# A change to a kernel

A Trainium2 kernel in Tile for eight cores. Each change is traced through the code before it is run; then its result is given, and at the end why.

## The inputs

From the reference program:

~~~python
D_MODEL = 1024
BATCH = 1
SEQ = 1024
DEPTH = 1
CHUNK = 64
BLOCK_Q = 128
SB_HEADS = 8
SB_HEAD_DIM = 64
SB_WIDTH = SB_HEADS * SB_HEAD_DIM
DIFF_HEADS = 4
DIFF_HEAD_DIM = 64
DIFF_WIDTH = DIFF_HEADS * 2 * DIFF_HEAD_DIM
REL_BUCKETS = 32
REL_MAX_DIST = 128
D_FF = 4 * D_MODEL
N_BRANCHES = 2
IN_COLS = 3 * SB_WIDTH + 3 * DIFF_WIDTH + N_BRANCHES * D_MODEL
NORM_EPS = 1e-6
kernel_name = "hybrid_stickbreak_diffattn_block"
_drawn_inputs = setup_float32
def setup_float32(seed: int = 0) -> dict:
    key = jax.random.key(0)
    ks = jax.random.split(key, 20)
    f32 = jnp.float32
    def w(k, shape, fan_in):
        return jax.random.normal(k, shape, f32) * (fan_in ** -0.5)
    def gain(k, shape):
        return 1.0 + 0.02 * jax.random.normal(k, shape, f32)
    return {
        "x": jax.random.normal(ks[0], (BATCH, SEQ, D_MODEL), f32),
        "w_in": w(ks[1], (DEPTH, D_MODEL, IN_COLS), D_MODEL),
        "w_sb_out": w(ks[2], (DEPTH, SB_WIDTH, D_MODEL), SB_WIDTH),
        "w_diff_out": w(ks[3], (DEPTH, DIFF_WIDTH, D_MODEL), DIFF_WIDTH),
        "w_o": w(ks[4], (DEPTH, D_MODEL, D_MODEL), D_MODEL),
        "lambda_q1": 0.1 * jax.random.normal(ks[5], (DEPTH, DIFF_HEAD_DIM), f32),
        "lambda_k1": 0.1 * jax.random.normal(ks[6], (DEPTH, DIFF_HEAD_DIM), f32),
        "lambda_q2": 0.1 * jax.random.normal(ks[7], (DEPTH, DIFF_HEAD_DIM), f32),
        "lambda_k2": 0.1 * jax.random.normal(ks[8], (DEPTH, DIFF_HEAD_DIM), f32),
        "w_subln": gain(ks[9], (DEPTH, 2 * DIFF_HEAD_DIM)),
        "rel_bias": 0.5 * jax.random.normal(ks[10], (REL_BUCKETS, DIFF_HEADS), f32),
        "g_pre_mix": gain(ks[11], (DEPTH, D_MODEL)),
        "g_post_mix": gain(ks[12], (DEPTH, D_MODEL)),
        "g_pre_mlp": gain(ks[13], (DEPTH, D_MODEL)),
        "g_post_mlp": gain(ks[14], (DEPTH, D_MODEL)),
        "w_up": w(ks[15], (DEPTH, D_MODEL, D_FF), D_MODEL),
        "w_down": w(ks[16], (DEPTH, D_FF, D_MODEL), D_FF),
    }
def setup_float32(seed=0):
    import zlib
    import numpy as np
    out = dict(_drawn_inputs(seed))
    spreads = {}
    factors = {'lambda_q1': 64.0,
     'w_subln': 4.401,
     'g_post_mix': 10.551,
     'g_pre_mlp': 12.679,
     'g_post_mlp': 18.233}
    for name, (base, spread) in spreads.items():
        noise = np.random.default_rng([zlib.crc32(name.encode()), seed]).standard_normal(out[name].shape)
        drawn = base * np.exp(spread * noise) if base else spread * noise
        out[name] = __import__('jax').numpy.asarray(drawn.astype(out[name].dtype))
    for name, factor in factors.items():
        out[name] = (out[name] * factor).astype(out[name].dtype)
    return out
def setup_inputs():
    return {k: jnp.asarray(v).astype(jnp.bfloat16) for k, v in setup_float32(0).items()}
~~~

## The kernel

This version passes the check below.

~~~python
import contextlib
import concourse.bass as bass
import concourse.tile as tile
from concourse import mybir
from concourse.libnrt import PhysicalAddress
from concourse.replica_groups import get_dma_mask_from_physical, logical_to_physical_core_id
F32 = mybir.dt.float32
BF = mybir.dt.bfloat16
AF = mybir.ActivationFunctionType
OP = mybir.AluOpType
AX = mybir.AxisListType
POOL = mybir.EngineType.Pool
ALL = [list(range(8))]
EPS = 1e-6
STARTS = [0, 1, 2, 3, 4, 5, 6, 7, 8, 12, 16, 23, 32, 46, 64, 91]
def input_shard_spec():
    return {
        "x": (None, ("core_a", "core_b", "hbm"), None),
        "rel_bias": (None, ("core_a", "core_b")),
        "w_up": (None, None, "hbm"),
        "w_down": (None, "hbm", None),
    }
def route(arm, rank):
    phys = logical_to_physical_core_id(int(arm.logical) - int(arm.logical) % 8 + rank)
    pa = PhysicalAddress.from_phys(phys)
    mask = get_dma_mask_from_physical(arm.pa.phys, phys)
    return dict(pid=pa.pnc, routing_id=pa.rid, dma_engine_mask=mask), bin(mask).count("1")
def kernel(tc, ins, outs):
    nc = tc.nc
    out = outs[0]
    x = ins["x"]
    w_in = ins["w_in"]
    pe, act, dve, pool = nc.tensor, nc.scalar, nc.vector, nc.gpsimd
    act.preload_act_table_set("natural_log_exp_and_others")
    st = contextlib.ExitStack()
    with st:
        cst = st.enter_context(tc.sbuf_pool(name="cst", bufs=1))
        sm = st.enter_context(tc.sbuf_pool(name="sm", bufs=2))
        early = contextlib.ExitStack()
        wk = early.enter_context(tc.sbuf_pool(name="wk", bufs=2))
        ps = st.enter_context(tc.psum_pool(name="ps", bufs=1))
        dram = st.enter_context(tc.tile_pool(name="dram", bufs=1, space=bass.MemoryType.DRAM))
        def bank(shape, dt, name):
            return ps.tile(shape, dt, name=name, tag="bank", bufs=7)
        ident = cst.tile([128, 128], BF, name="ident")
        pool.memset(ident[:], 1.0)
        pool.affine_select(ident[:], ident[:], pattern=[[1, 128]], compare_op=OP.is_equal, fill=0.0, base=0, channel_multiplier=-1)
        identf = cst.tile([128, 128], F32, name="identf")
        onesf = cst.tile([128, 128], F32, name="onesf")
        dve.memset(onesf[:], 1.0)
        epsc = cst.tile([128, 1], F32, name="epsc")
        dve.memset(epsc[:], EPS)
        xown = cst.tile([128, 1024], BF, name="xown")
        nc.sync.dma_start(out=xown[:], in_=x[0, :, :])
        gcol = cst.tile([17, 128], BF, name="gcol")
        nc.sync.dma_start(out=gcol[0:8, :], in_=ins["g_pre_mix"][0, :].rearrange("(k p) -> k p", p=128))
        nc.sync.dma_start(out=gcol[8:16, :], in_=ins["g_pre_mlp"][0, :].rearrange("(k p) -> k p", p=128))
        nc.sync.dma_start(out=gcol[16:17, :], in_=ins["w_subln"][0:1, :])
        pid = nc.partition_id()
        wA = cst.tile([128, 8, 128], BF, name="wA")
        wB = cst.tile([128, 8, 128], BF, name="wB")
        wV = cst.tile([128, 8, 128], BF, name="wV")
        def wcols(off, n):
            return w_in[0, :, bass.ds(off, n)].rearrange("(k p) n -> p k n", p=128)
        nc.sync.dma_start(out=wA[:, :, 0:64], in_=wcols(pid * 64, 64))
        nc.sync.dma_start(out=wA[:, :, 64:128], in_=wcols(pid * 64 + 1536, 64))
        nc.sync.dma_start(out=wB[:, :, 0:64], in_=wcols(pid * 64 + 512, 64))
        nc.sync.dma_start(out=wB[:, :, 64:128], in_=wcols(pid * 64 + 2048, 64))
        tab0 = cst.tile([1, 32], BF, name="tab0")
        nc.sync.dma_start(out=tab0[:], in_=ins["rel_bias"][:, 0:1].rearrange("b o -> o b"))
        wsb = cst.tile([128, 4, 1024], BF, name="wsb")
        wG = cst.tile([128, 8, 2048], BF, name="wG", tag="wG")
        wdf = cst.tile([128, 4, 1024], BF, name="wdf")
        wo = cst.tile([128, 8, 1024], BF, name="wo")
        wup = cst.tile([128, 8, 2048], BF, name="wup")
        gpostB = cst.tile([128, 1024], BF, name="gpostB")
        gpmB = cst.tile([128, 1024], BF, name="gpmB")
        lams = []
        for n in ("lambda_q1", "lambda_k1", "lambda_q2", "lambda_k2"):
            lt = cst.tile([128, 64], BF, name="l_" + n)
            lams.append((lt, ins[n][0:1, :].to_broadcast([128, 64])))
        queue = []
        paced = []
        def sync_dep(a, b):
            tc.add_manual_dep(a.ins, b.ins.name, mybir.DependencyInfo(mybir.DependencyClass.Sync, mybir.DependencyReason.DATA), reason="pace")
        def pload(dst, src, first=None):
            d = nc.sync.dma_start(out=dst, in_=src)
            if first is not None:
                sync_dep(d, first)
            if paced:
                tc.add_manual_dep(d.ins, paced[-1].ins.name, mybir.DependencyInfo(mybir.DependencyClass.NoSync, mybir.DependencyReason.DATA), reason="order")
            if len(paced) >= 3:
                sync_dep(d, paced[-3])
            paced.append(d)
            return d
        def load_rest(first):
            pload(wV[:, :, 0:64], wcols(pid * 64 + 1024, 64), first)
            pload(wV[:, :, 64:128], wcols(pid * 64 + 2560, 64))
            for k in range(8):
                pload(wG[:, k, :], w_in[0, 128 * k:128 * k + 128, 3072:5120])
            for k in range(2):
                pload(wsb[:, 2 * k:2 * k + 2, :], ins["w_sb_out"][0, 256 * k:256 * k + 256, :].rearrange("(k p) n -> p k n", p=128))
            for lt, src in lams:
                pload(lt[:], src)
            for k in range(2):
                pload(wdf[:, 2 * k:2 * k + 2, :], ins["w_diff_out"][0, 256 * k:256 * k + 256, :].rearrange("(k p) n -> p k n", p=128))
            for k in range(4):
                pload(wo[:, 2 * k:2 * k + 2, :], ins["w_o"][0, 256 * k:256 * k + 256, :].rearrange("(k p) n -> p k n", p=128))
            pload(gpostB[:], ins["g_post_mix"][0:1, :].to_broadcast([128, 1024]))
            for k in range(2):
                pload(wup[:, k, :], ins["w_up"][0, 128 * k:128 * k + 128, :])
        ntri = cst.tile([128, 128], BF, name="ntri")
        pool.memset(ntri[:], -1.0)
        pool.affine_select(ntri[:], ntri[:], pattern=[[-1, 128]], compare_op=OP.is_ge, fill=0.0, base=0, channel_multiplier=1)
        nones = cst.tile([128, 128], BF, name="nones")
        pool.memset(nones[:], -1.0)
        cap = cst.tile([128, 128], BF, name="cap")
        pool.memset(cap[:], 3.0e38)
        pool.affine_select(cap[:], cap[:], pattern=[[1, 128]], compare_op=OP.is_gt, fill=0.0, base=0, channel_multiplier=-1)
        hTs = [cst.tile([128, 8, 4, 128], BF, name="hT%d" % i, tag="hT%d" % i) for i in range(2)]
        zb = cst.tile([128, 512], BF, name="zb")
        dve.memset(zb[:], 0.0)
        def warm(n):
            wb = bank([128, 512], F32, "wb")
            for _ in range(n):
                pe.matmul(wb[:], lhsT=zb[:, 0:128], rhs=zb[:], start=True, stop=True)
        qTs = cst.tile([128, 1024], BF, name="qTs")
        qTd = cst.tile([128, 1024], BF, name="qTd")
        dve.memset(qTs[64:128, :], 0.0)
        dve.memset(qTd[0:64, :], 0.0)
        kT = cst.tile([128, 1024], BF, name="kT")
        V = cst.tile([128, 3, 8, 64], BF, name="V")
        lcum = cst.tile([128, 1024], BF, name="lcum")
        dve.memset(lcum[:], 0.0)
        yps = ps.tile([128, 8, 64], F32, name="yps", tag="acc", bufs=1)
        def rms_rstd(ss, scale, name, bias=None, w=1):
            r = sm.tile([128, w], F32, name=name)
            act.activation(r[:], ss, AF.Ln, scale=scale, bias=epsc[:] if bias is None else bias)
            act.activation(r[:], r[:], AF.Exp, scale=-0.5)
            return r
        PEe, ACTe, DVEe = (mybir.EngineType.PE, mybir.EngineType.Activation, mybir.EngineType.DVE)
        order = contextlib.ExitStack()
        order.enter_context(tc.manual_schedule(engines={PEe, ACTe, DVEe}))
        dve.tensor_copy(identf[:], ident[:])
        ss = sm.tile([128, 1], F32, name="ss")
        warm(5)
        junk = wk.tile([128, 1024], BF, name="P", bufs=3)
        act.activation(junk[:], xown[:], AF.Square, accum_out=ss[:])
        r = rms_rstd(ss[:], 1.0 / 1024, "rstd")
        pt = [bank([128, n, 128], BF, "pt") for n in (4, 4)]
        gps = bank([128, 32], BF, "gps")
        for k in range(8):
            pe.transpose(pt[k // 4][:, k % 4, :], xown[:, 128 * k:128 * k + 128], ident[:])
            if k == 2:
                pe.transpose(gps[:, 0:17], gcol[:], ident[0:17, 0:17])
        gT = cst.tile([128, 17], BF, name="gT")
        dve.tensor_copy(gT[:], gps[:, 0:17])
        gTf = cst.tile([128, 16], F32, name="gTf")
        dve.tensor_copy(gTf[:], gps[:, 0:16])
        subw = cst.tile([128, 1], F32, name="subw")
        xg = cst.tile([128, 8, 128], BF, name="xg")
        dve.tensor_tensor(xg[:, 0:4, :], pt[0][:], gT[:, 0:4].unsqueeze(2).to_broadcast([128, 4, 128]), OP.mult)
        for k in range(4, 8):
            act.activation(xg[:, k, :], pt[1][:, k - 4, :], AF.Copy, scale=gTf[:, k:k + 1])
        rall = cst.tile([128, 8, 132], F32, name="rall")
        pay = cst.tile([128, 132], F32, name="pay")
        dve.memset(pay[:, 128:132], 0.0)
        hown = cst.tile([128, 8, 128], BF, name="hown")
        with tc.collective(replica_groups=ALL, shared_outs=[hTs[0][:], hTs[1][:], rall[:]], sems=3, stream="h") as cc:
            incs = []
            for i in range(2):
                incs.append(cc.remote_dma_broadcast_einops(hTs[i][:].rearrange("p r k c -> p r (k c)"), xg[:, 4 * i:4 * i + 4, :].rearrange("p k c -> p (k c)"), remote_sem=cc.sems[i], repeat="R p f -> S p R f"))
            sem2 = cc.sems[2]
            dg = cst.tile([128, 128], F32, name="dg")
            dve.tensor_scalar(dg[:], identf[:], r[:], None, OP.mult)
            prs = bank([128, 128], F32, "prs")
            pe.matmul(prs[:], lhsT=onesf[:], rhs=dg[:], start=True, stop=True)
            warm(14)
            dve.tensor_copy(pay[:, 0:128], prs[:])
            dve.tensor_copy(pay[:, 128:129], r[:])
            inc2 = cc.remote_dma_broadcast_einops(rall[:], pay[:], remote_sem=sem2, repeat="R p f -> S p R f")
            dve.tensor_tensor(hown[:], xg[:], pay[:, 0:128].unsqueeze(1).to_broadcast([128, 8, 128]), OP.mult)
            dve.tensor_scalar(subw[:], gT[:, 16:17], 0.8, None, OP.mult)
            tab = cst.tile([1, 32], F32, name="tab")
            tabf = cst.tile([1, 32], F32, name="tabf")
            dve.tensor_copy(tabf[:], tab0[:])
            dve.tensor_scalar(tab[:], tabf[:], tabf[0:1, 15:16], None, OP.subtract)
            gvec = cst.tile([1, 384], BF, name="gvec")
            dve.memset(gvec[:], 0.0)
            for b in range(16):
                lo = STARTS[b]
                hi = STARTS[b + 1] - 1 if b < 15 else 255
                if b < 15:
                    dve.tensor_copy(gvec[0:1, 255 - hi:255 - lo + 1], tab[0:1, b:b + 1].to_broadcast([1, hi - lo + 1]))
                lo2, hi2 = max(lo, 1), min(hi, 63)
                if hi2 >= lo2:
                    dve.tensor_copy(gvec[0:1, 255 + lo2:255 + hi2 + 1], tab[0:1, 16 + b:17 + b].to_broadcast([1, hi2 - lo2 + 1]))
            gd = dram.tile([1, 384], BF, name="gd")
            nc.gpsimd.dma_start(out=gd[:], in_=gvec[:])
            brev = cst.tile([128, 256], BF, name="brev")
            gap = gd[:]
            nc.gpsimd.dma_start(out=brev[:], in_=bass.AP(gap.tensor, gap.offset, [[1, 128], [1, 256]]))
            pool.memset(brev[64:128, 192:256], -1.0e30)
            jrev = cst.tile([128, 128], BF, name="jrev")
            pool.memset(jrev[:], 1.0)
            pool.affine_select(jrev[:], jrev[:], pattern=[[1, 128]], compare_op=OP.is_equal, fill=0.0, base=-127, channel_multiplier=1)
            for i in range(2):
                cc.wait_inc(cc.sems[i], incs[i], acquire=[hTs[i][:]])
            cc.wait_inc(sem2, inc2, acquire=[rall[:]])
        last = {}
        PRI = {
            ('qk', 0): 0.18, ('v', 0): 0.34, ('g', 0): 0.97, ('qk', 1): 0.16, ('v', 1): 0.09, ('g', 1): 1.2,
            ('qk', 2): 0.16, ('v', 2): 0.09, ('g', 2): 1.04, ('qk', 3): 0.16, ('v', 3): 0.31, ('g', 3): 1.91,
            ('df', 0): 0.64, ('sb', 0, 0): 0.26, ('sb', 0, 1): 0.52, ('df', 1): 0.62, ('sb', 1, 0): -0.24, ('sb', 1, 1): 0.14,
            ('df', 2): 0.71, ('sb', 2, 0): 0.07, ('sb', 2, 1): 0.34, ('df', 3): 0.63, ('sb', 3, 0): 0.04, ('sb', 3, 1): 0.02,
            ('df', 4): 0.19, ('sb', 4, 0): 2.66, ('sb', 4, 1): 0.04, ('df', 5): 0.29, ('sb', 5, 0): -0.29, ('sb', 5, 1): 0.01,
            ('df', 6): 0.28, ('sb', 6, 0): 0.93, ('sb', 6, 1): 0.04, ('df', 7): 0.3, ('sb', 7, 0): 1.79, ('sb', 7, 1): -0.01,
            'lam': 1.26, 'so': 0.86, 'vx': 2.82, 'm': 0.38, 'lc': -0.0,
        }
        ALLOW = {"bank": 7, "sb": 6, "df": 3}
        FREE = {"pe": 0.0, "act": 0.0, "dve": 0.0}
        slots = {r: [0.0] * n for r, n in ALLOW.items()}
        done = {}
        units = []
        last = {}
        def op(eng, cost, need=(), alloc=None, free=None, sets=(), lat=0.25):
            return dict(eng=eng, cost=cost, need=need, alloc=alloc or {}, free=free or {}, sets=sets, lat=lat)
        def add(name, gen, t=0.0):
            units.append([PRI.get(name, 0.0), gen, next(gen), t])
        def run_units():
            while units:
                best = None
                for u in units:
                    o = u[2]
                    if any(k not in done for k in o["need"]) or any(len(slots[r]) < n for r, n in o["alloc"].items()):
                        continue
                    t = max([u[3], FREE.get(o["eng"], 0.0)] + [done[k] for k in o["need"]])
                    for r, n in o["alloc"].items():
                        t = max(t, sorted(slots[r])[n - 1])
                    key = t + u[0]
                    if best is None or key < best[0]:
                        best = (key, t, u)
                assert best is not None, [u[2] for u in units]
                _, t, u = best
                o = u[2]
                for r, n in o["alloc"].items():
                    slots[r] = sorted(slots[r])[n:]
                end = t + o["cost"]
                if o["eng"] in FREE:
                    FREE[o["eng"]] = end
                for r, n in o["free"].items():
                    slots[r] += [end + 0.2] * n
                for k in o["sets"]:
                    done[k] = end + o["lat"]
                try:
                    u[2] = next(u[1])
                    u[3] = end + (0.08 if u[2]["eng"] == o["eng"] else o["lat"])
                except StopIteration:
                    units.remove(u)
        PC = 0.0005
        def AC(n):
            return 0.07 + 0.00083 * n
        def DC(n):
            return 0.08 + 0.00104 * n
        def u_qk(p):
            c0 = 256 * p
            for i in range(4):
                half = i // 2
                yield op("pe", 1024 * PC, alloc={"bank": 1} if i == 0 else None, need=[("h", half)])
                if i == 0:
                    pab = bank([128, 512], F32, "pab")
                wt, cc0 = (wB, 256) if i % 2 else (wA, 0)
                for k in range(4):
                    last.setdefault("pe", pe.matmul(pab[:, cc0:cc0 + 256], lhsT=wt[:, 4 * half + k, :], rhs=hTs[half][:, 2 * p:2 * p + 2, k, :], start=(i == 0 and k == 0), stop=(half == 1 and k == 3), skip_group_check=True))
            pq = pab[:, 0:256].rearrange("p (t c) -> p t c", t=2)
            pk = pab[:, 256:512].rearrange("p (t c) -> p t c", t=2)
            rs = rall[:, 2 * p:2 * p + 2, 0:128]
            def v2(tile_, lo):
                return tile_[lo:lo + 64, c0:c0 + 256].rearrange("p (t c) -> p t c", t=2)
            yield op("dve", DC(256), sets=[("q", 2 * p), ("q", 2 * p + 1)])
            dve.scalar_tensor_tensor(v2(qTs, 0), pq[0:64], 0.125, rs[0:64], OP.mult, OP.mult)
            yield op("dve", DC(256), sets=[("k", 2 * p), ("k", 2 * p + 1)])
            dve.tensor_tensor(kT[:, c0:c0 + 256].rearrange("p (t c) -> p t c", t=2), pk, rs, OP.mult)
            yield op("dve", DC(256), sets=[("qd", 2 * p), ("qd", 2 * p + 1)], free={"bank": 1})
            dve.scalar_tensor_tensor(v2(qTd, 64), pq[64:128], 0.125, rs[64:128], OP.mult, OP.mult)
        def u_v(p):
            for i in range(4):
                half, u = i // 2, i % 2
                yield op("pe", 512 * PC, alloc={"bank": 1} if i == 0 else None, need=[("wV",), ("h", half)])
                if i == 0:
                    pv = bank([128, 2, 128], F32, "pv")
                for k in range(4):
                    pe.matmul(pv[:, u, :], lhsT=hTs[half][:, 2 * p + u, k, :], rhs=wV[:, 4 * half + k, :], start=(i == 0 and k == 0), stop=(half == 1 and k == 3), skip_group_check=True)
            for u in range(2):
                t = 2 * p + u
                yield op("act", AC(128), sets=[("v", t)], free={"bank": 1} if u else None)
                act.activation(V[:, 0:2, t, :], pv[:, u, :].rearrange("p (a d) -> p a d", a=2), AF.Copy, scale=rall[:, t, 128:129])
        def u_vx():
            yield op("none", 4.0, need=[("v", t) for t in range(8)], sets=[("vd",)])
            with tc.collective(replica_groups=ALL, shared_outs=[V[:, 2]], sems=1, stream="v") as cc:
                (sem,) = cc.sems
                for arm in tc.SwitchCoreId([POOL], n=128):
                    to, n = route(arm, (int(arm.logical) % 8) ^ 1)
                    cc.remote_dma(V[:, 2], V[:, 1], remote_sem=sem, **to)
                cc.wait_inc(sem, 16, acquire=[V[:, 2]])
        def u_lcum(j, c, L, lo, hi):
            n = hi - lo
            need = [("o1", j, c)] + ([("lc", j + 1, c)] if j < 4 * c + 3 else [])
            yield op("dve", 0.07 + 0.00055 * n, need=need, sets=[("lc", j, c)])
            dve.tensor_tensor(lcum[:, lo:hi], lcum[:, lo:hi], L[:, :n], OP.add)
        def u_stick(j, c):
            lo, hi = max(128 * j, 512 * c), 512 * c + 512
            n = hi - lo
            qn = [("q", t) for t in range(lo // 128, hi // 128)]
            yield op("pe", n * PC, need=[("k", j)] + qn, alloc={"bank": 1, "sb": 1})
            z = bank([128, 512], F32, "z")
            pe.matmul(z[:, :n], lhsT=kT[:, 128 * j:128 * j + 128], rhs=qTs[:, lo:hi], start=True, stop=True)
            yield op("act", AC(n))
            e = wk.tile([128, 512], F32, name="e", bufs=6)
            act.activation(e[:, :n], z[:, :n], AF.Exp)
            yield op("act", AC(n), sets=[("ln", j, c)])
            last["ln"] = act.activation(e[:, :n], e[:, :n], AF.Ln, bias=1.0)
            yield op("dve", DC(n))
            L = wk.tile([128, 512], BF, name="L", bufs=6)
            dve.scalar_tensor_tensor(L[:, :n], z[:, :n], 20.0, e[:, :n], OP.max, OP.min)
            diag = lo == 128 * j
            if diag:
                yield op("dve", 0.14)
                dve.tensor_tensor(L[:, 0:128], L[:, 0:128], cap[:], OP.min)
            yield op("pe", n * PC)
            pe.matmul(z[:, :n], lhsT=ntri[:], rhs=L[:, :n], start=False, stop=True, skip_group_check=True)
            if j < 4 * c + 3:
                yield op("pe", n * PC, need=[("lc", j + 1, c)], sets=[("o1", j, c)])
                pe.matmul(z[:, :n], lhsT=nones[:], rhs=lcum[:, lo:hi], start=False, stop=True, skip_group_check=True)
            else:
                done[("o1", j, c)] = 0.0
            if j > 0:
                add("lc", u_lcum(j, c, L, lo, hi), FREE["pe"])
            yield op("act", AC(n), free={"bank": 1})
            w = wk.tile([128, 512], BF, name="w", bufs=6)
            act.activation(w[:, :n], z[:, :n], AF.Exp)
            if diag:
                yield op("dve", 0.14)
                dve.tensor_tensor(w[:, 0:128], w[:, 0:128], cap[:], OP.min)
            first = (j, c) == (7, 1)
            yield op("pe", n // 128 * 64 * PC, need=[("v", j)] + ([] if first else [("pv", 7, 1)]), sets=[("pv", j, c)], free={"sb": 1})
            for a in range(n // 128):
                t = lo // 128 + a
                pe.matmul(yps[:, t, :], lhsT=w[:, 128 * a:128 * a + 128], rhs=V[:, 0, j, :], start=first, stop=(j == 0), skip_group_check=True)
        dsend = cst.tile([128, 8, 128], BF, name="dsend")
        def u_diff(t):
            nk = 128 * (t + 1)
            cks = [(a, min(a + 512, nk)) for a in range(0, nk, 512)]
            nc_ = len(cks)
            ss_ = []
            for i, (a, b) in enumerate(cks):
                yield op("pe", (b - a + 128) * PC, need=[("qd", t), ("bias",)] + [("k", j) for j in range(a // 128, b // 128)] + ([("s", t + 1)] if t < 7 else []), alloc={"bank": 1, "df": 1} if i == 0 else {"bank": 1}, sets=[("s", t)] if i == nc_ - 1 else [])
                s_ = bank([128, 512], F32, "s_")
                ss_.append(s_)
                pe.matmul(s_[:, :b - a], lhsT=qTd[:, 128 * t:128 * t + 128], rhs=kT[:, a:b], start=True, stop=True)
                for o in range(2):
                    kt = t - 1 + o
                    if a <= 128 * kt < b:
                        pe.matmul(s_[:, 128 * kt - a:128 * kt - a + 128], lhsT=jrev[:], rhs=brev[:, 128 * o:128 * o + 128], start=False, stop=True, skip_group_check=True)
            nm = sm.tile([128, 2], F32, name="nm", bufs=4)
            for i, (a, b) in enumerate(cks):
                yield op("dve", DC(b - a))
                dve.tensor_reduce(nm[:, i:i + 1], ss_[i][:, :b - a], AX.X, OP.max, negate=True)
            if nc_ == 2:
                yield op("dve", 0.1)
                dve.tensor_tensor(nm[:, 0:1], nm[:, 0:1], nm[:, 1:2], OP.min)
            P = wk.tile([128, 1024], BF, name="P", bufs=3)
            l = sm.tile([128, 2], F32, name="l", bufs=4)
            for i, (a, b) in enumerate(cks):
                yield op("act", AC(b - a) + 0.1, free={"bank": 1})
                act.activation(P[:, a:b], ss_[i][:, :b - a], AF.Exp, bias=nm[:, 0:1], accum_out=l[:, i:i + 1])
            yield op("pe", nk * PC, alloc={"bank": 1})
            tp = bank([128, 8, 128], BF, "tp")
            for j in range(t + 1):
                pe.transpose(tp[:, j, :], P[:, 128 * j:128 * j + 128], ident[:])
            h = (t + 2) // 2
            PT = wk.tile([128, 8, 128], BF, name="PT", bufs=3)
            yield op("dve", DC(128 * (t + 1)), free={"bank": 1})
            dve.tensor_copy(PT[:, 0:t + 1, :], tp[:, 0:t + 1, :])
            yield op("pe", nk * PC, need=[("vd",)], alloc={"bank": 1})
            o_ = bank([128, 128], F32, "o_")
            for j in range(t + 1):
                pe.matmul(o_[:], lhsT=PT[:, j, :], rhs=V[:, 1:3, j, :], start=(j == 0), stop=(j == t))
            yield op("dve", 0.5, free={"bank": 1, "df": 1}, sets=[("d", t)])
            rl = sm.tile([128, 1], F32, name="rl", bufs=4)
            if nc_ == 2:
                dve.tensor_tensor(l[:, 0:1], l[:, 0:1], l[:, 1:2], OP.add)
            dve.reciprocal(rl[:], l[:, 0:1])
            dve.tensor_scalar(dsend[:, t, :], o_[:], rl[:], None, OP.mult)
        sg = cst.tile([128, 16, 128], BF, name="sg")
        def u_gate(g):
            for m in range(4):
                yield op("pe", 1024 * PC, need=[("wG",)], alloc={"bank": 1} if m == 0 else None)
                if m == 0:
                    pg = bank([128, 4, 128], F32, "pg")
                c = 128 * (4 * g + m)
                for k in range(8):
                    pe.matmul(pg[:, m, :], lhsT=wG[:, k, c:c + 128], rhs=hown[:, k, :], start=(k == 0), stop=(k == 7))
            eg = wk.tile([128, 512], F32, name="e", bufs=6)[:].rearrange("p (m c) -> p m c", m=4)
            yield op("act", AC(512), free={"bank": 1})
            act.activation(eg, pg[:], AF.Exp, scale=-1.0)
            yield op("act", AC(512))
            act.activation(eg, eg, AF.Ln, bias=1.0)
            yield op("act", AC(512), sets=[("g", g)])
            act.activation(sg[:, 4 * g:4 * g + 4, :], eg, AF.Exp, scale=-1.0)
        ysend = cst.tile([128, 8, 64], BF, name="ysend")
        yrecv = cst.tile([128, 8, 64], BF, name="yrecv")
        yT = cst.tile([128, 4, 128], BF, name="yT")
        t1 = cst.tile([128, 8, 128], BF, name="t1")
        def u_sbout():
            yield op("dve", DC(512), need=[("pv", 0, 0), ("pv", 0, 1)])
            dve.tensor_copy(ysend[:], yps[:])
            with tc.collective(replica_groups=ALL, shared_outs=[yrecv[:]], sems=1, stream="a") as cc:
                (sem,) = cc.sems
                inc = cc.remote_dma_broadcast_einops(yrecv[:], ysend[:], remote_sem=sem, rearrange="R p S f -> S p R f")
                cc.wait_inc(sem, inc, acquire=[yrecv[:]])
            yield op("none", 5.0)
            yield op("pe", 512 * PC, alloc={"bank": 1})
            tpy = bank([128, 4, 128], BF, "tpy")
            yr = yrecv[:].rearrange("p (a b) f -> p a (b f)", b=2)
            for a in range(4):
                pe.transpose(tpy[:, a, :], yr[:, a, :], ident[:])
            yield op("dve", DC(512), free={"bank": 1})
            dve.tensor_copy(yT[:], tpy[:])
            for hh in range(2):
                yield op("pe", 2048 * PC, need=[("g", hh)], alloc={"bank": 1})
                psb = bank([128, 4, 128], F32, "psb")
                for nt in range(4):
                    for k in range(4):
                        c = 128 * (4 * hh + nt)
                        pe.matmul(psb[:, nt, :], lhsT=wsb[:, k, c:c + 128], rhs=yT[:, k, :], start=(k == 0), stop=(k == 3))
                yield op("dve", DC(512), free={"bank": 1}, sets=[("t1", hh)])
                sl = slice(4 * hh, 4 * hh + 4)
                dve.tensor_tensor(t1[:, sl, :], sg[:, sl, :], psb[:], OP.mult)
        neglam = cst.tile([128, 1], F32, name="neglam")
        mT = cst.tile([128, 8, 128], BF, name="mT")
        drecv = cst.tile([128, 8, 128], BF, name="drecv")
        def u_dx():
            yield op("none", 0.0, need=[("d", t) for t in range(8)])
            with tc.collective(replica_groups=ALL, shared_outs=[drecv[:]], sems=1, stream="a") as cc:
                (sem,) = cc.sems
                inc = cc.remote_dma_broadcast_einops(drecv[:], dsend[:], remote_sem=sem, rearrange="R p S f -> S p R f")
                cc.wait_inc(sem, inc, acquire=[drecv[:]])
            yield op("none", 2.7)
            dr = drecv[:].rearrange("p (h b) f -> p h b f", b=2)
            yd = wk.tile([128, 512], F32, name="e", bufs=6)[:].rearrange("p (h c) -> p h c", h=4)
            for o in range(2):
                yield op("dve", 0.42)
                ydi = dve.scalar_tensor_tensor(yd[:, :, 64 * o:64 * o + 64], dr[:, :, 1, 64 - 64 * o:128 - 64 * o], neglam[:], dr[:, :, 0, 64 * o:64 * o + 64], OP.mult, OP.add)
            load_down(ydi)
            ydq = wk.tile([128, 512], F32, name="e", bufs=6)[:].rearrange("p (h c) -> p h c", h=4)
            dss = wk.tile([128, 4], F32, name="dss", bufs=1)
            yield op("dve", 0.7, sets=[("dss",)])
            dve.tensor_tensor(ydq[:, 2:4, :], yd[:, 2:4, :], yd[:, 2:4, :], OP.mult)
            dve.tensor_reduce(dss[:, 2:4], ydq[:, 2:4, :], AX.X, OP.add)
            yield op("act", 0.9)
            for h in range(2):
                act.activation(ydq[:, h, :], yd[:, h, :], AF.Square, accum_out=dss[:, h:h + 1])
            drs = rms_rstd(dss[:], 1.0 / 128, "drs", w=4)
            ydn = wk.tile([128, 4, 128], BF, name="ydn", bufs=1)
            yield op("act", 0.4)
            for h in range(2):
                act.activation(ydn[:, h, :], yd[:, h, :], AF.Copy, scale=drs[:, h:h + 1])
            yield op("dve", 0.3)
            dve.tensor_tensor(ydn[:, 2:4, :], yd[:, 2:4, :], drs[:, 2:4].unsqueeze(2).to_broadcast([128, 2, 128]), OP.mult)
            ydT = wk.tile([128, 4, 128], BF, name="ydT", bufs=1)
            tpd = []
            for h in range(2):
                yield op("pe", 0.13, alloc={"bank": 1})
                tpd.append(bank([128, 2, 128], BF, "tpd"))
                for a in range(2):
                    pe.transpose(tpd[h][:, a, :], ydn[:, 2 * h + a, :], ident[:])
            yield op("act", 0.3, free={"bank": 1})
            act.activation(ydT[:, 0:2, :], tpd[0][:], AF.Copy, scale=subw[:])
            yield op("dve", 0.3, free={"bank": 1})
            dve.tensor_scalar(ydT[:, 2:4, :], tpd[1][:], subw[:], None, OP.mult)
            for q_ in range(4):
                yield op("pe", 1024 * PC, alloc={"bank": 1})
                pdf = bank([128, 2, 128], F32, "pdf")
                for nn in range(2):
                    nt = 2 * q_ + nn
                    for k in range(4):
                        pe.matmul(pdf[:, nn, :], lhsT=wdf[:, k, 128 * nt:128 * nt + 128], rhs=ydT[:, k, :], start=(k == 0), stop=(k == 3))
                add("m", u_merge(q_, pdf), FREE["pe"] + 0.2)
        def u_merge(q_, pdf):
            sl = slice(2 * q_, 2 * q_ + 2)
            yield op("dve", 0.55, need=[("t1", q_ // 2), ("g", 2 + q_ // 2)], free={"bank": 1})
            dve.tensor_tensor(mT[:, sl, :], sg[:, 8 + 2 * q_:10 + 2 * q_, :], pdf[:], OP.mult)
            dve.tensor_tensor(mT[:, sl, :], mT[:, sl, :], t1[:, sl, :], OP.add)
        def u_lam():
            lsum = wk.tile([128, 2], F32, name="lsum", bufs=1)
            lj = wk.tile([128, 64], F32, name="lj", bufs=1)
            for i in range(2):
                yield op("dve", 0.3, need=[("lamw",)])
                dve.tensor_tensor(lj[:], lams[2 * i][0][:], lams[2 * i + 1][0][:], OP.mult)
                dve.tensor_reduce(lsum[:, i:i + 1], lj[:], AX.X, OP.add)
            lexp = wk.tile([128, 2], F32, name="lexp", bufs=1)
            yield op("act", 0.1)
            act.activation(lexp[:], lsum[:], AF.Exp)
            yield op("dve", 0.2)
            dve.tensor_tensor(neglam[:], lexp[:, 1:2], lexp[:, 0:1], OP.subtract)
            dve.tensor_scalar(neglam[:], neglam[:], 0.2, None, OP.subtract)
        wdn = cst.tile([128, 16, 1024], BF, name="wdn", tag="wG")
        def load_down(first):
            for k in range(2, 8):
                pload(wup[:, k, :], ins["w_up"][0, 128 * k:128 * k + 128, :], first if k == 2 else None)
            pload(gpmB[:], ins["g_post_mlp"][0:1, :].to_broadcast([128, 1024]))
            for k in range(8):
                pload(wdn[:, 2 * k:2 * k + 2, :], ins["w_down"][0, 256 * k:256 * k + 256, :].rearrange("(k p) n -> p k n", p=128))
        def u_load():
            yield op("none", 0.0, need=[("q", 7)])
            load_rest(last["pe"])
        sticks = [(7, 1), (6, 1), (5, 1), (4, 1), (3, 1), (3, 0), (2, 1), (2, 0), (1, 1), (1, 0), (0, 1), (0, 0)]
        done[("h", 0)] = 0.0
        done[("h", 1)] = 3.0
        done[("bias",)] = 8.0
        done[("wG",)] = 20.0
        done[("wV",)] = 6.5
        add("vx", u_vx())
        add("ld", u_load())
        for i, p in enumerate((3, 2, 1, 0)):
            add(("qk", p), u_qk(p))
            add(("v", p), u_v(p))
        for j, c in sticks:
            add(("sb", j, c), u_stick(j, c))
        for i, t in enumerate(range(7, -1, -1)):
            add(("df", t), u_diff(t))
        add("so", u_sbout())
        add("dx", u_dx())
        done[("lamw",)] = 35.0
        add("lam", u_lam())
        for g in range(4):
            add(("g", g), u_gate(g))
        run_units()
        order.close()
        early.close()
        late = st.enter_context(tc.sbuf_pool(name="late", bufs=1, reuse_waits="tile"))
        po = [bank([128, 512], F32, "po") for _ in range(2)]
        for c, ks in ((0, range(4)), (1, range(4)), (0, range(4, 8)), (1, range(4, 8))):
            for k in ks:
                pe.matmul(po[c][:], lhsT=mT[:, k, :], rhs=wo[:, k, 512 * c:512 * c + 512], start=(k == 0), stop=(k == 7))
        ss1 = late.tile([128, 2], F32, name="ss1")
        junk1 = late.tile([128, 1024], BF, name="junk1")
        pg1 = late.tile([128, 1024], BF, name="pg1")
        for c in range(2):
            sl = slice(512 * c, 512 * c + 512)
            act.activation(junk1[:, sl], po[c][:], AF.Square, accum_out=ss1[:, c:c + 1])
            dve.tensor_tensor(pg1[:, sl], po[c][:], gpostB[:, sl], OP.mult)
        b1 = late.tile([128, 1], F32, name="b1")
        dve.tensor_scalar(b1[:], ss1[:, 0:1], 1.0 / 1024, EPS, OP.mult, OP.add)
        r1 = rms_rstd(ss1[:, 1:2], 1.0 / 1024, "r1", bias=b1[:])
        dr1 = late.tile([128, 128], BF, name="dr1")
        dve.tensor_scalar(dr1[:], ident[:], r1[:], None, OP.mult)
        x2T = late.tile([128, 8, 128], BF, name="x2T")
        cuts = ((0, 2), (2, 5), (5, 8))
        tpx = [bank([128, b - a, 128], F32, "tpx") for a, b in cuts]
        for (a, b), tp_ in zip(cuts, tpx):
            for k in range(a, b):
                pe.matmul(tp_[:, k - a, :], lhsT=xown[:, 128 * k:128 * k + 128], rhs=ident[:], start=(k == a), stop=False, skip_group_check=True)
        for (a, b), tp_ in zip(cuts, tpx):
            for k in range(a, b):
                pe.matmul(tp_[:, k - a, :], lhsT=pg1[:, 128 * k:128 * k + 128], rhs=dr1[:], start=False, stop=True, skip_group_check=True)
            if a == 0:
                for k in range(a, b):
                    act.activation(x2T[:, k, :], tp_[:, k - a, :], AF.Copy, scale=gTf[:, 8 + k:9 + k])
            else:
                dve.tensor_tensor(x2T[:, a:b, :], tp_[:], gT[:, 8 + a:8 + b].unsqueeze(2).to_broadcast([128, b - a, 128]), OP.mult)
        x2 = late.tile([128, 1024], BF, name="x2")
        for c in range(2):
            sl = slice(512 * c, 512 * c + 512)
            dve.scalar_tensor_tensor(x2[:, sl], pg1[:, sl], r1[:], xown[:, sl], OP.mult, OP.add)
        xpT = late.tile([128, 8, 128], BF, name="xpT")
        with tc.collective(replica_groups=ALL, shared_outs=[xpT[:]], sems=1, stream="x") as cc:
            (sem,) = cc.sems
            for arm in tc.SwitchCoreId([POOL], n=128):
                to, n = route(arm, (int(arm.logical) % 8) ^ 1)
                cc.remote_dma(xpT[:], x2T[:], remote_sem=sem, **to)
            cc.wait_inc(sem, 16, acquire=[xpT[:]])
        ss2 = late.tile([128, 1], F32, name="ss2")
        act.activation(junk1[:], x2[:], AF.Square, accum_out=ss2[:])
        r2 = rms_rstd(ss2[:], 1.0 / 1024, "r2")
        r2s = late.tile([128, 1], F32, name="r2s")
        dve.tensor_tensor(r2s[:], r2[:], r2[:], OP.mult)
        r24 = late.tile([128, 1], F32, name="r24")
        dve.tensor_scalar(r24[:], r2s[:], r2s[:], 1.0 / 1024, OP.mult, OP.mult)
        uT = late.tile([128, 2, 16, 128], BF, name="uT")
        def up(slot, src):
            for g in range(4):
                pu = bank([128, 4, 128], F32, "pu")
                for m in range(4):
                    c = 128 * (4 * g + m)
                    for k in range(8):
                        pe.matmul(pu[:, m, :], lhsT=wup[:, k, c:c + 128], rhs=src[:, k, :], start=(k == 0), stop=(k == 7))
                rl_ = late.tile([128, 4, 128], BF, name="rl_", bufs=2)
                act.activation(rl_[:], pu[:], AF.Relu)
                dve.tensor_tensor(uT[:, slot, 4 * g:4 * g + 4, :], rl_[:], rl_[:], OP.mult)
        up(0, x2T)
        up(1, xpT)
        def down(slot, name):
            pd = [bank([128, 512], F32, name) for _ in range(2)]
            for c in range(2):
                for k in range(16):
                    pe.matmul(pd[c][:], lhsT=uT[:, slot, k, :], rhs=wdn[:, k, 512 * c:512 * c + 512], start=(k == 0), stop=(k == 15))
            return pd
        pdp = down(1, "pdp")
        part = late.tile([128, 1024], BF, name="part")
        for c in range(2):
            sl = slice(512 * c, 512 * c + 512)
            act.activation(part[:, sl], pdp[c][:], AF.Copy)
        prv = late.tile([128, 1024], BF, name="prv")
        with tc.collective(replica_groups=ALL, shared_outs=[prv[:]], sems=1, stream="p") as cc:
            (sem,) = cc.sems
            for arm in tc.SwitchCoreId([POOL], n=128):
                to, n = route(arm, (int(arm.logical) % 8) ^ 1)
                cc.remote_dma(prv[:], part[:], remote_sem=sem, **to)
            cc.wait_inc(sem, 16, acquire=[prv[:]])
        mg = late.tile([128, 1024], F32, name="mg")
        ss3 = late.tile([128, 3], F32, name="ss3")
        b3 = late.tile([128, 1], F32, name="b3")
        for i, (a, b) in enumerate(((0, 512), (512, 768), (768, 1024))):
            pdo = bank([128, 512], F32, "pdo")
            n = b - a
            for k in range(16):
                pe.matmul(pdo[:, :n], lhsT=uT[:, 0, k, :], rhs=wdn[:, k, a:b], start=(k == 0), stop=(k == 15))
                if k == 12:
                    pe.matmul(pdo[:, :n], lhsT=ident[:], rhs=prv[:, a:b], start=False, stop=False)
            act.activation(junk1[:, a:b], pdo[:, :n], AF.Square, accum_out=ss3[:, i:i + 1])
            dve.scalar_tensor_tensor(mg[:, a:b], pdo[:, :n], r2s[:], gpmB[:, a:b], OP.mult, OP.mult)
            if i == 1:
                dve.tensor_tensor(b3[:], ss3[:, 0:1], ss3[:, 1:2], OP.add)
                dve.tensor_scalar(b3[:], b3[:], r24[:], EPS, OP.mult, OP.add)
        r3 = rms_rstd(ss3[:, 2:3], r24[:], "r3", bias=b3[:])
        fins = []
        for c in range(2):
            sl = slice(512 * c, 512 * c + 512)
            fin = late.tile([128, 512], BF, name="fin%d" % c)
            dve.scalar_tensor_tensor(fin[:], mg[:, sl], r3[:], x2[:, sl], OP.mult, OP.add)
            fins.append(fin)
        falls = [cst.tile([128, 4, 2, 512], BF, name="fall%d" % c, tag="hT%d" % c) for c in range(2)]
        parts = [falls[c][:, i] for c in range(2) for i in range(4)]
        with tc.collective(replica_groups=ALL, shared_outs=parts, sems=8, stream="g") as cc:
            sems = cc.sems
            for arm in tc.SwitchCoreId([POOL], n=128):
                r = int(arm.logical) % 8
                if r:
                    to, n = route(arm, 0)
                    for c in range(2):
                        cc.remote_dma(falls[c][:, r // 2, r % 2, :], fins[c][:], remote_sem=sems[4 * c + r // 2], **to)
                else:
                    cc.wait_entry_barrier(synchronizes=parts)
                    base = int(arm.logical)
                    me = arm.pa.phys
                    for c in range(2):
                        for i in range(4):
                            tot = 0
                            for q in (2 * i, 2 * i + 1):
                                if q:
                                    src = logical_to_physical_core_id(base + q)
                                    tot += bin(get_dma_mask_from_physical(src, me)).count("1")
                            cc.wait_inc(sems[4 * c + i], tot, acquire=[parts[4 * c + i]])
        with tc.If(pid == 0):
            for c in range(2):
                sl = slice(512 * c, 512 * c + 512)
                nc.sync.dma_start(out=out[0, 0:128, sl], in_=fins[c][:])
                nc.scalar.dma_start(out=out[0, 128:256, sl], in_=falls[c][:, 0, 1, :])
                for i in range(1, 4):
                    eng = nc.sync if i % 2 else nc.scalar
                    eng.dma_start(out=out[0, 256 * i:256 * i + 256, sl].rearrange("(r p) f -> p r f", p=128), in_=falls[c][:, i])
~~~

## The check

Each version is built for the chip and then run in the instruction-level simulator with its race detector on. The run must end, and the outputs must be finite and agree with the reference within bounds. A version can fail by a data race, a semaphore race, a deadlock, NaN or inf, wrong values, a read of memory that it has not written, or a refusal by the build. The simulator fills memory that was never written with NaN and refuses most reads of bytes that still belong to an earlier tile. Tile gives a tile its slot at its first write; tiles of one tag take their slots in the order in which the code first writes them, while other ready work may be reordered; a deadlock over slots is found when the kernel is built.

## Change 1, to the kernel above

~~~diff
--- before.py
+++ after.py
@@ -209,13 +209,13 @@
             cc.wait_inc(sem2, inc2, acquire=[rall[:]])
         last = {}
         PRI = {
-            ('qk', 0): 0.18, ('v', 0): 0.34, ('g', 0): 0.97, ('qk', 1): 0.16, ('v', 1): 0.09, ('g', 1): 1.2,
-            ('qk', 2): 0.16, ('v', 2): 0.09, ('g', 2): 1.04, ('qk', 3): 0.16, ('v', 3): 0.31, ('g', 3): 1.91,
-            ('df', 0): 0.64, ('sb', 0, 0): 0.26, ('sb', 0, 1): 0.52, ('df', 1): 0.62, ('sb', 1, 0): -0.24, ('sb', 1, 1): 0.14,
-            ('df', 2): 0.71, ('sb', 2, 0): 0.07, ('sb', 2, 1): 0.34, ('df', 3): 0.63, ('sb', 3, 0): 0.04, ('sb', 3, 1): 0.02,
-            ('df', 4): 0.19, ('sb', 4, 0): 2.66, ('sb', 4, 1): 0.04, ('df', 5): 0.29, ('sb', 5, 0): -0.29, ('sb', 5, 1): 0.01,
-            ('df', 6): 0.28, ('sb', 6, 0): 0.93, ('sb', 6, 1): 0.04, ('df', 7): 0.3, ('sb', 7, 0): 1.79, ('sb', 7, 1): -0.01,
-            'lam': 1.26, 'so': 0.86, 'vx': 2.82, 'm': 0.38, 'lc': -0.0,
+            ('qk', 0): 0.17, ('v', 0): 0.1, ('g', 0): 0.95, ('qk', 1): 0.11, ('v', 1): 0.27, ('g', 1): 1.16,
+            ('qk', 2): 0.08, ('v', 2): 0.1, ('g', 2): 1.29, ('qk', 3): 0.01, ('v', 3): 0.1, ('g', 3): 1.66,
+            ('df', 0): 0.73, ('sb', 0, 0): 0.74, ('sb', 0, 1): 0.56, ('df', 1): 0.66, ('sb', 1, 0): 0.04, ('sb', 1, 1): 0.23,
+            ('df', 2): 0.96, ('sb', 2, 0): 0.14, ('sb', 2, 1): 0.05, ('df', 3): 0.71, ('sb', 3, 0): -0.1, ('sb', 3, 1): 0.04,
+            ('df', 4): 0.56, ('sb', 4, 0): 3.14, ('sb', 4, 1): 0.08, ('df', 5): 0.51, ('sb', 5, 0): 0.22, ('sb', 5, 1): 0.09,
+            ('df', 6): 0.04, ('sb', 6, 0): 0.08, ('sb', 6, 1): 0.06, ('df', 7): 0.31, ('sb', 7, 0): 1.87, ('sb', 7, 1): 0.02,
+            'lam': 1.1, 'so': 1.19, 'm': 3.49, 'vx': 4.55, 'lc': 0.14,
         }
         ALLOW = {"bank": 7, "sb": 6, "df": 3}
         FREE = {"pe": 0.0, "act": 0.0, "dve": 0.0}
@@ -380,7 +380,7 @@
                 pe.transpose(tp[:, j, :], P[:, 128 * j:128 * j + 128], ident[:])
             h = (t + 2) // 2
             PT = wk.tile([128, 8, 128], BF, name="PT", bufs=3)
-            yield op("dve", DC(128 * (t + 1)), free={"bank": 1})
+            yield op("dve", 0.08 + 0.07 * (t + 1), free={"bank": 1})
             dve.tensor_copy(PT[:, 0:t + 1, :], tp[:, 0:t + 1, :])
             yield op("pe", nk * PC, need=[("vd",)], alloc={"bank": 1})
             o_ = bank([128, 128], F32, "o_")
@@ -425,7 +425,7 @@
             yr = yrecv[:].rearrange("p (a b) f -> p a (b f)", b=2)
             for a in range(4):
                 pe.transpose(tpy[:, a, :], yr[:, a, :], ident[:])
-            yield op("dve", DC(512), free={"bank": 1})
+            yield op("dve", 0.34, free={"bank": 1})
             dve.tensor_copy(yT[:], tpy[:])
             for hh in range(2):
                 yield op("pe", 2048 * PC, need=[("g", hh)], alloc={"bank": 1})
@@ -463,11 +463,10 @@
                 act.activation(ydq[:, h, :], yd[:, h, :], AF.Square, accum_out=dss[:, h:h + 1])
             drs = rms_rstd(dss[:], 1.0 / 128, "drs", w=4)
             ydn = wk.tile([128, 4, 128], BF, name="ydn", bufs=1)
-            yield op("act", 0.4)
-            for h in range(2):
-                act.activation(ydn[:, h, :], yd[:, h, :], AF.Copy, scale=drs[:, h:h + 1])
-            yield op("dve", 0.3)
-            dve.tensor_tensor(ydn[:, 2:4, :], yd[:, 2:4, :], drs[:, 2:4].unsqueeze(2).to_broadcast([128, 2, 128]), OP.mult)
+            yield op("dve", 0.48, sets=[("ydn",)])
+            dve.tensor_tensor(ydn[:, 1:4, :], yd[:, 1:4, :], drs[:, 1:4].unsqueeze(2).to_broadcast([128, 3, 128]), OP.mult)
+            yield op("act", 0.2)
+            act.activation(ydn[:, 0, :], yd[:, 0, :], AF.Copy, scale=drs[:, 0:1])
             ydT = wk.tile([128, 4, 128], BF, name="ydT", bufs=1)
             tpd = []
             for h in range(2):
@@ -540,20 +539,23 @@
         order.close()
         early.close()
         late = st.enter_context(tc.sbuf_pool(name="late", bufs=1, reuse_waits="tile"))
-        po = [bank([128, 512], F32, "po") for _ in range(2)]
-        for c, ks in ((0, range(4)), (1, range(4)), (0, range(4, 8)), (1, range(4, 8))):
+        pieces = ((0, 512), (512, 768), (768, 1024))
+        po = [bank([128, b - a], F32, "po") for a, b in pieces]
+        for i, ks in ((0, range(4)), (1, range(4)), (2, range(4)), (0, range(4, 8)), (1, range(4, 8)), (2, range(4, 8))):
+            a, b = pieces[i]
             for k in ks:
-                pe.matmul(po[c][:], lhsT=mT[:, k, :], rhs=wo[:, k, 512 * c:512 * c + 512], start=(k == 0), stop=(k == 7))
-        ss1 = late.tile([128, 2], F32, name="ss1")
+                pe.matmul(po[i][:], lhsT=mT[:, k, :], rhs=wo[:, k, a:b], start=(k == 0), stop=(k == 7))
+        ss1 = late.tile([128, 3], F32, name="ss1")
         junk1 = late.tile([128, 1024], BF, name="junk1")
         pg1 = late.tile([128, 1024], BF, name="pg1")
-        for c in range(2):
-            sl = slice(512 * c, 512 * c + 512)
-            act.activation(junk1[:, sl], po[c][:], AF.Square, accum_out=ss1[:, c:c + 1])
-            dve.tensor_tensor(pg1[:, sl], po[c][:], gpostB[:, sl], OP.mult)
         b1 = late.tile([128, 1], F32, name="b1")
-        dve.tensor_scalar(b1[:], ss1[:, 0:1], 1.0 / 1024, EPS, OP.mult, OP.add)
-        r1 = rms_rstd(ss1[:, 1:2], 1.0 / 1024, "r1", bias=b1[:])
+        for i, (a, b) in enumerate(pieces):
+            act.activation(junk1[:, a:b], po[i][:], AF.Square, accum_out=ss1[:, i:i + 1])
+            dve.tensor_tensor(pg1[:, a:b], po[i][:], gpostB[:, a:b], OP.mult)
+            if i == 1:
+                dve.tensor_tensor(b1[:], ss1[:, 0:1], ss1[:, 1:2], OP.add)
+                dve.tensor_scalar(b1[:], b1[:], 1.0 / 1024, EPS, OP.mult, OP.add)
+        r1 = rms_rstd(ss1[:, 2:3], 1.0 / 1024, "r1", bias=b1[:])
         dr1 = late.tile([128, 128], BF, name="dr1")
         dve.tensor_scalar(dr1[:], ident[:], r1[:], None, OP.mult)
         x2T = late.tile([128, 8, 128], BF, name="x2T")
@@ -665,8 +667,9 @@
                             cc.wait_inc(sems[4 * c + i], tot, acquire=[parts[4 * c + i]])
         with tc.If(pid == 0):
             for c in range(2):
+                nc.sync.dma_start(out=out[0, 0:128, 512 * c:512 * c + 512], in_=fins[c][:])
+            for c in range(2):
                 sl = slice(512 * c, 512 * c + 512)
-                nc.sync.dma_start(out=out[0, 0:128, sl], in_=fins[c][:])
                 nc.scalar.dma_start(out=out[0, 128:256, sl], in_=falls[c][:, 0, 1, :])
                 for i in range(1, 4):
                     eng = nc.sync if i % 2 else nc.scalar
~~~

### Trace

1. The hunks, in order.
 - `PRI`: new numbers for every unit. This changes the emission order of PE, ACT and DVE inside `manual_schedule`. It touches tags `bank`, `e`, `L`, `w`, `P` and `PT`, the `lcum` chain, `yps`, `wG`/`wdn`, and the first read of `wV` and `neglam`.
 - `u_diff`: the modelled cost of the `PT` copy falls.
 - `u_sbout`: the modelled cost of the `yT` copy falls to 0.34.
 - `u_dx`: `ydn` rows 1..3 are now scaled on DVE and row 0 on ACT. A key `("ydn",)` is set.
 - Late part: `po` becomes three `bank` tiles of 512, 256 and 256 columns, `ss1` becomes [128, 3], and `b1` is the sum of two pieces.
 - Output: both `fins` DMAs on the sync queue come before those of `falls`.

2. Can the new order overfill `bank`? `run_units` skips a unit when `len(slots[r]) < n`, and a slot returns to the list only when the freeing op is emitted. So at most seven `bank` tiles are live in code order, whatever PRI says. With `yps` that makes 8 banks of 2 KiB.
 Can all holders wait for one another? A two-chunk diff holds one bank and asks for another, but `("s", t + 1)` lets only one diff be between its chunks. That cannot use up the pool.

3. Can the stick order invert? Once six `sb` slots are taken, the remaining keys are (1,0) 0.04, (2,1) 0.05, (2,0) 0.14, (1,1) 0.23, (0,1) 0.56 and (0,0) 0.74. So (1,0) may start before (2,0).
 It then waits at `need=[("lc", j + 1, c)]`, holding one sb and one bank. The five other sb slots turn over, (2,0) takes one, and its `lc` is emitted before the `nones` matmul of (1,0). The read of `lcum` still follows the add it needs.

4. The `L` ring has 6 slots, and the last reader is `u_lcum`, which is not counted in `sb`. Could a seventh `L` be emitted on DVE ahead of the first one's `lc`? `lc` has PRI 0.14 and becomes ready when its `o1` is emitted. A seventh `L` needs an sb slot, hence a finished pv, which comes after the `w` Exp and its latency. At that distance 0.14 is small.
 For `e` (6 slots), sticks hold one only from Exp to `L`. Gates hold one across three ACT ops, and `yd`/`ydq` come after all diffs. No printed priority keeps seven open.

5. `yps`: only (7,1) has `start=first`, on one 128-column block, and every other pv needs `("pv", 7, 1)`. `u_sbout` waits only for `("pv", 0, 0)` and `("pv", 0, 1)`. Could pv(1,c) be emitted later than pv(0,c)?
 (0,c) cannot do its `o1` before `lc(1,c)`, and its PRI is 0.56 or 0.74 against 0.23 and 0.04. pv(1,c) therefore precedes it, and `so` adds 1.19 more.

6. `wV` is written by `load_rest`, emitted when `("q", 7)` is done. With the new qk values the PE order by hand is: qk3 op0 0–0.51, qk2 op0 to 1.02, qk3 op1 to 1.54, qk2 op1 to 2.05, qk1 op0 to 2.56, qk0 op0 to 3.07, qk3 op2 to 3.58, qk2 op2 to 4.10, qk3 op3 to 4.61.
 The q evacuation runs 4.86–5.20, and its key is done at about 5.45. `u_v` needs `done[("wV",)] = 6.5`, so its first key is 6.6. The loads are written in the code before the reads.

7. `neglam` is read in `u_dx` with no `need`. The lam unit has `done[("lamw",)] = 35.0` and PRI 1.1. Its last op is ready near 36.3, so its key is near 37.4. Is the first `yd` op later than that?
 PE work before all `d` is roughly 8.2 (qk), 4.1 (v), 8 (sticks), 7.7 (diffs) and up to 8.2 (gates), or 36 in all. DVE work is about 28 starting from 4.6, even with the cheaper `PT` cost. Then `yield op("none", 2.7)` and latencies add about 3.2.
 If the gates ran entirely after the diffs the margin would be thin. They start at 20 with PRI near 1 and fill PE gaps, so `d` should end at about 34 or later. Lam's PRI also dropped from 1.26 to 1.1, which brings its writes earlier. The exact schedule is not computed here, so this remains a small risk.

8. `wdn` shares the tag and slot of `wG`, and `load_down(ydi)` follows the first `yd` ops. Gates are likely to be emitted earlier. Gate 3 goes from 1.91 to 1.66, gate 1 from 1.2 to 1.16, and gate 2 rises from 1.04 to 1.29. `dx` leaves PE idle for at least 2.7, longer than any gate's penalty, so pending gate matmuls win there.

9. `vx` at 4.55 delays emission of the exchange, but every `o_` matmul needs `("vd",)`. `V[:, 2]` is acquired before it is read. `m` at 3.49 only holds up to four `pdf` banks for longer. When nothing cheaper is left the merges are emitted, so all of `mT` is written before `wo` reads it.

10. `ydn`: DVE reads `drs[:, 1:4]` broadcast to [128, 3, 128] and writes rows 1..3, while ACT writes row 0 with `scale=drs[:, 0:1]`. The rows are disjoint and all four are covered. `drs` comes from ACT, and Tile orders the DVE read. The transposes read `ydn[:, 2 * h + a, :]` afterwards. All operands are in SBUF with the engines' normal forms. `("ydn",)` has no reader, which is harmless.

11. `po`: (0,512), (512,768) and (768,1024) cover 1024 columns. Each piece has its own tile and start at k=0, stop at k=7. On `first_mm` the Trainium skill states that bits are cleared over the whole 2 KiB bank. Separate bank slots keep the three interleaved groups from clearing each other.
 Three `po` and three `tpx` make 6 ≤ 7 slots. `tpx` waits on `dr1`, which waits only on `po`, so there is no circle.

12. Statistics: `b1` = (ss1[0] + ss1[1])/1024 + EPS, and `r1` = exp(-0.5·ln(ss1[2]/1024 + b1)), which is the full mean square. ss1 columns 0 and 1 are written by ACT in trips 0 and 1, before the i == 1 read. `junk1` and `pg1` are filled over all 1024 columns. ACT and DVE both read one `po` bank; Tile serializes same-bank pairs.

13. Output: `fins[0]` and `fins[1]` go to rows 0..127 and the rest to 128..1023, all disjoint. Both `fins` are written before the `If`.

14. Weighing: the arithmetic, banks and coverage close. The riskiest access is the unguarded read of `neglam` under the new order. The work totals in step 7 put lam's writes first, though by estimate. The forecast is a pass, with a small chance of an order fault from the new priorities.

Verdict before the run: it passes the check (chance of passing: 87 in 100).

### Result

The version passed the check.

## Why change 1 passed

A near version read memory that it had not written, or went out of bounds:

~~~text
concourse.bass_interp.WorkerFailure: Worker process crashed during simulation: 1 (exit code 1), 4 (exit code 1), 5 (exit code 1), 6 (exit code 1), 7 (exit code 1), 8 (exit code 1)
Worker 1 raised RuntimeError: Attempt to read data for sbuf tensor neglam_293 (id: 60) accessed memory that's uninitialized
(The other workers' errors are in this exception's `raised`, and on stderr.)
~~~

From that version to this one:

~~~diff
--- before.py
+++ after.py
@@ -210,11 +210,11 @@
         last = {}
         PRI = {
-            ('qk', 0): 0.14, ('v', 0): 0.23, ('g', 0): 1.06, ('qk', 1): 0.08, ('v', 1): 0.15, ('g', 1): 0.79,
-            ('qk', 2): 0.02, ('v', 2): 0.23, ('g', 2): 1.29, ('qk', 3): -0.01, ('v', 3): 0.07, ('g', 3): 1.78,
-            ('df', 0): 0.63, ('sb', 0, 0): 0.66, ('sb', 0, 1): 0.61, ('df', 1): 0.76, ('sb', 1, 0): 0.07, ('sb', 1, 1): 0.52,
-            ('df', 2): 0.63, ('sb', 2, 0): -0.06, ('sb', 2, 1): 0.52, ('df', 3): 0.63, ('sb', 3, 0): 0.03, ('sb', 3, 1): 0.07,
-            ('df', 4): 0.4, ('sb', 4, 0): 1.54, ('sb', 4, 1): 0.13, ('df', 5): 0.45, ('sb', 5, 0): 2.8, ('sb', 5, 1): -0.11,
-            ('df', 6): 0.39, ('sb', 6, 0): 1.32, ('sb', 6, 1): 0.04, ('df', 7): 0.14, ('sb', 7, 0): 2.11, ('sb', 7, 1): -0.0,
-            'lam': 1.55, 'so': 1.13, 'vx': 1.12, 'm': 2.25, 'lc': -0.01,
+            ('qk', 0): 0.17, ('v', 0): 0.1, ('g', 0): 0.95, ('qk', 1): 0.11, ('v', 1): 0.27, ('g', 1): 1.16,
+            ('qk', 2): 0.08, ('v', 2): 0.1, ('g', 2): 1.29, ('qk', 3): 0.01, ('v', 3): 0.1, ('g', 3): 1.66,
+            ('df', 0): 0.73, ('sb', 0, 0): 0.74, ('sb', 0, 1): 0.56, ('df', 1): 0.66, ('sb', 1, 0): 0.04, ('sb', 1, 1): 0.23,
+            ('df', 2): 0.96, ('sb', 2, 0): 0.14, ('sb', 2, 1): 0.05, ('df', 3): 0.71, ('sb', 3, 0): -0.1, ('sb', 3, 1): 0.04,
+            ('df', 4): 0.56, ('sb', 4, 0): 3.14, ('sb', 4, 1): 0.08, ('df', 5): 0.51, ('sb', 5, 0): 0.22, ('sb', 5, 1): 0.09,
+            ('df', 6): 0.04, ('sb', 6, 0): 0.08, ('sb', 6, 1): 0.06, ('df', 7): 0.31, ('sb', 7, 0): 1.87, ('sb', 7, 1): 0.02,
+            'lam': 1.1, 'so': 1.19, 'm': 3.49, 'vx': 4.55, 'lc': 0.14,
         }
         ALLOW = {"bank": 7, "sb": 6, "df": 3}
~~~

The weakest place is `neglam`. `u_dx` reads it as `neglam[:]`, yet its entry has only `need=[("d", t) for t in range(8)]`; no key stands for the two DVE writes that end `u_lam`. By the code, among the ops whose `need` and slots are met, `run_units` emits the one with the smallest `t + u[0]`, so arithmetic alone puts writer before reader. If the read is emitted first, Tile sees no earlier write to wait for.

`u_lam` starts at `done[("lamw",)] = 35.0`. On free engines its last op is ready at 36.28, so with `'lam': 1.1` its key is 37.38. `u_dx` has no PRI entry, so its offset is 0.0. The pass shows that its first `yd` op came later than lam's.

The near version differs only in `PRI`. There `'lam': 1.55` gives 37.83 on the same assumption, and the other offsets move the end of the diffs. Its message, "neglam_293 ... uninitialized", is that read emitted before the writes. Which offset tipped it is not run: likely lam's 0.45 together with the shifted diffs and gates. The rule comes from the code, the symptom from the message.

On a chip. No chip run of this version is shown, and a pass in the simulator leaves that open.

The trace in hindsight. The forecast was right. Step 7 decided it: it found the unguarded read and lam's key, but its closing was an estimate.

Step 14 is false: "The work totals in step 7 put lam's writes first". Step 7's 34 plus 3.2 is 37.2, below lam's 37.4, so the totals left the order open.

Step 7, "starting from 4.6": the first DVE evacuation starts at 4.86, as step 6 has it.

Step 5, "on one 128-column block": `yps[:, t, :]` is 64 columns.

Steps 4, 5 and 8 rested on estimated order for the `L` and `e` rings, the pv order and the gates. The pass settles those doubts, and `neglam`, for this `PRI` in the simulator.

To carry over. When a change retunes priorities in a hand-written emission scheduler, list each read whose `need` omits its writer's key, and compute both emission keys rather than estimating them from work totals.
